# A change to a kernel

A Trainium2 kernel in Tile. Each change is traced through the code before it is run; then its result is given, and at the end why.

## The inputs

From the reference program:

~~~python
D_MODEL = 1024
BATCH = 1
SEQ = 512
DEPTH = 2
GRID_W = 64
CHUNK = 128
EPS = 1e-6
MIX_WIDTH = D_MODEL
RET_HEADS = 8
RET_DH = (MIX_WIDTH // 2) // RET_HEADS
RET_WIDTH = RET_HEADS * RET_DH
ROPE_BASE = 10000.0
NA_HEADS = 8
NA_DH = (MIX_WIDTH // 2) // NA_HEADS
NA_WIDTH = NA_HEADS * NA_DH
NA_WIN_R = 8
NA_WIN_C = 16
NA_QBLK = 16
AB_IN_DIM = 4 * RET_WIDTH + 3 * NA_WIDTH
SSD_INNER = 2 * D_MODEL
SSD_HEADDIM = 64
SSD_HEADS = SSD_INNER // SSD_HEADDIM
SSD_GROUPS = 4
SSD_HPG = SSD_HEADS // SSD_GROUPS
SSD_STATE = 128
SSD_CONV = 5
SSD_XBC = SSD_INNER + 2 * SSD_GROUPS * SSD_STATE
SSD_IN_DIM = SSD_INNER + SSD_XBC + 2 * SSD_HEADS
FFN_DIM = 2816
FFN_CONV = 3
N_EVEN = (DEPTH + 1) // 2
N_ODD = DEPTH // 2
kernel_name = 'hybrid_retention_natten_ssd_encoder'
~~~

The reference program's inputs, by name, type and shape:

~~~text
x: float32 [1, 512, 1024]
norm_mix_pre: float32 [2, 1024]
norm_mix_post: float32 [2, 1024]
norm_ffn_pre: float32 [2, 1024]
norm_ffn_post: float32 [2, 1024]
ab_w_in: float32 [1, 1024, 3584]
ab_ret_decay_logit: float32 [1, 2, 8]
ab_ret_gn_g: float32 [1, 512]
ab_na_rpb: float32 [1, 8, 15, 31]
ab_w_out: float32 [1, 1024, 1024]
c_w_in: float32 [1, 1024, 5184]
c_conv_w: float32 [1, 5, 3072]
c_conv_b: float32 [1, 3072]
c_dt_bias: float32 [1, 2, 32]
c_a_log: float32 [1, 2, 32]
c_d_skip: float32 [1, 32]
c_norm_g: float32 [1, 2048]
c_w_out: float32 [1, 2048, 1024]
ffn_w_up: float32 [2, 1024, 5632]
ffn_conv_w: float32 [2, 3, 5632]
ffn_conv_b: float32 [2, 5632]
ffn_w_down: float32 [2, 2816, 1024]
~~~

## The kernel

This version passes the check below.

~~~python
from contextlib import ExitStack
import concourse.bass as bass
import concourse.tile as tile
from concourse import mybir
from concourse.masks import make_identity
F32 = mybir.dt.float32
R32 = mybir.dt.float32r
BF16 = mybir.dt.bfloat16
AF = mybir.ActivationFunctionType
ALU = mybir.AluOpType
PSUM = bass.MemoryType.PSUM
DRAM = bass.MemoryType.DRAM
P = 128
S = 512
NT = S // P
D = 1024
KD = D // P
EPS = 1e-6
FFN = 2816
NF = FFN // P
class Env:
    def __init__(self, ctx, tc):
        self.tc, self.nc = tc, tc.nc
        nc = self.nc
        pool = lambda name, bufs, **kw: ctx.enter_context(tc.tile_pool(name=name, bufs=bufs, **kw))
        self.const = pool("const", 1)
        self.res = pool("res", 1)
        self.wst = pool("wst", 3)
        self.whi = pool("whi", 4)
        self.wlo = pool("wlo", 4)
        self.gain = pool("gain", 2)
        self.tmp = pool("tmp", 7)
        self.small = pool("small", 6)
        pool("pad", 1).tile([P, 32], F32, name="pad")
        self.mm = pool("mm", 4, space=PSUM)
        self.px = pool("px", 4, space=PSUM)
        self.dram = pool("dram", 1, space=DRAM)
        head = self.const.tile([P, 96 + P], F32, name="head")
        self.ident, self.mhalf = head[:, 96:], head[:, 0:1]
        make_identity(nc, self.ident)
        nc.vector.memset(self.mhalf, -0.5)
        self.x = self.res.tile([P, NT, D], F32, name="x")
        self.xh = self.res.tile([P, KD, S], R32, name="xh")
        self.xl = self.res.tile([P, KD, S], R32, name="xl")
        self.late, self.xs = [], {}
    def wunit(self, src, parts=None):
        nc = self.nc
        st = self.wst.tile([P, 1024], F32, name="wst")
        nc.sync.dma_start(st, src)
        halves = slice(0, 512), slice(512, 1024)
        if parts is None:
            hi, lo = self.whi.tile([P, 1024], R32, name="whi"), self.wlo.tile([P, 1024], R32, name="wlo")
            with self.tc.high_priority(60):
                self.split(hi, lo, st)
            return [(hi[:, c], lo[:, c]) for c in halves]
        with self.tc.high_priority(60):
            for j, c in enumerate(halves):
                self.split(parts[j], parts[j + 2], st[:, c])
        return [(parts[j], parts[j + 2]) for j in range(2)]
    def bcast(self, row):
        g = self.gain.tile([P, D], F32, name="gain")
        self.nc.sync.dma_start(g, row.partition_broadcast(P))
        return g
    def split(self, hi, lo, src):
        self.nc.scalar.copy(hi, src)
        self.nc.vector.tensor_tensor(lo, src, hi.bitcast(F32), op=ALU.subtract)
    def mm3(self, out, lh, ll, rh, rl, first, last):
        mm = self.nc.tensor.matmul
        mm(out, lh, rh, start=first, stop=False)
        mm(out, ll, rh, start=False, stop=False)
        mm(out, lh, rl, start=False, stop=last)
    def together(self, products, inputs):
        for m in products:
            for i in inputs:
                self.tc.add_manual_dep(m.ins, i.ins.name, mybir.DependencyInfo(
                    mybir.DependencyClass.Sync, mybir.DependencyReason.DATA))
    def proj_fm(self, out, w, c0=0, c1=S):
        for k in range(KD):
            hi, lo = w[k // 4]
            c = slice(k % 4 * P, k % 4 * P + P)
            self.mm3(out[:, c0:c1], hi[:, c], lo[:, c],
                     self.xh[:, k, c0:c1], self.xl[:, k, c0:c1], k == 0, k == KD - 1)
    def inv_rms(self, name, a, b=None):
        nc = self.nc
        v = self.small.tile([P, 1], F32, name="v_" + name)
        nc.vector.tensor_scalar(v, a, EPS, b, op0=ALU.add, **({"op1": ALU.add} if b is not None else {}))
        r = self.small.tile([P, 1], F32, name="r_" + name)
        nc.gpsimd.tensor_tensor(r, v, self.mhalf, op=ALU.pow)
        return r
    def sumsq(self, src, n, name):
        s = self.small.tile([P, 1], F32, name=name)
        w = src.shape[-1]
        junk = self.tmp.tile([P, w], BF16, name="junk", tag="tmp")
        self.nc.scalar.activation(junk, src, AF.Square, scale=float(n) ** -0.5, accum_out=s)
        return s
    def norm(self, t, g_pre):
        nc = self.nc
        ss = self.sumsq(self.x[:, t, :], D, "ssx")
        r = self.inv_rms("x", ss)
        self.xs[t] = []
        for h in range(2):
            c = slice(h * 512, (h + 1) * 512)
            xs = self.tmp.tile([P, 512], F32, name="xs", tag="tmp")
            nc.vector.scalar_tensor_tensor(xs, self.x[:, t, c], r, g_pre[:, c], op0=ALU.mult, op1=ALU.mult)
            self.xs[t].append(xs)
    def turn(self, t):
        nc = self.nc
        for h, xs in enumerate(self.xs[t]):
            pt = self.px.tile([P, 4, P], F32, name="pt", tag="px")
            for j in range(4):
                nc.tensor.transpose(pt[:, j], xs[:, j * P:(j + 1) * P], self.ident)
            o = (slice(None), slice(h * 4, h * 4 + 4), slice(t * P, (t + 1) * P))
            self.split(self.xh[o], self.xl[o], pt)
    def post_half(self, st, t, n, ps, g_post, eng=None, m=None):
        nc = self.nc
        s = self.sumsq(ps, D, f"ssm{n}")
        if m is None:
            m = self.tmp.tile([P, 512], F32, name="mg", tag="tmp")
        (eng or nc.vector).tensor_tensor(m, ps, g_post[:, n * 512:(n + 1) * 512], op=ALU.mult)
        st.setdefault(t, []).append((s, m))
    def finish(self, steps, st, done):
        for step in steps.split():
            t = int(step[1])
            if step[0] == "x":
                self.post_norm(st, t)
            elif step[0] == "s":
                done(t)
            elif t in self.xs:
                self.turn(t)
    def flush(self):
        if self.late:
            self.late.pop(0)()
    def post_norm(self, st, t):
        nc = self.nc
        (s0, m0), (s1, m1) = st[t]
        r = self.inv_rms("m", s0, s1)
        for h, m in enumerate((m0, m1)):
            xs = self.x[:, t, h * 512:(h + 1) * 512]
            nc.vector.scalar_tensor_tensor(xs, m, r, xs, op0=ALU.mult, op1=ALU.add)
DOWN = ("x0 s0", "x1 s1 t0", "x2 s2 t1", "x3 s3")
LATE = ("t2", "t3")
def down_tm(E, batches, w_dram, act, g_post, done, extra):
    st, ps = {}, {}
    nk = w_dram.shape[1] * 2
    k0 = [0, 0]
    for b, parts in enumerate(batches):
        last = b == len(batches) - 1
        ws = [(n, k0[n] + 2 * i, w_dram[n, k0[n] // 2 + i]) for n, u in parts for i in range(u)]
        ws = [(n, k, E.wunit(w, extra(i) if last else None)) for i, (n, k, w) in enumerate(ws)]
        for n, u in parts:
            k0[n] += 2 * u
        for t in range(NT):
            tt = slice(t * P, (t + 1) * P)
            for n, k1, w in ws:
                if k1 == 0:
                    late = len(ps) >= NT and last and len(parts) > 1 and t == 0
                    ps[n, t] = (E.px if late else E.mm).tile([P, 512], F32, name="mm", tag="px" if late else "mm")
                for i in range(2):
                    ah, al = act(k1 + i)
                    E.mm3(ps[n, t], ah[:, tt], al[:, tt], *w[i], k1 + i == 0, k1 + i == nk - 1)
                if k1 + 2 == nk:
                    E.post_half(st, t, n, ps[n, t], g_post)
            if last:
                E.finish(DOWN[t], st, done)
    E.late += [lambda s=s: E.finish(s, st, done) for s in LATE]
def ffn(E, w_up, cw, w_down, g_post_row, done):
    nc, tc = E.nc, E.tc
    with ExitStack() as ctx:
        hp = ctx.enter_context(tc.tile_pool(name="ffn_h", bufs=NF))
        cp = ctx.enter_context(tc.tile_pool(name="ffn_c", bufs=1))
        cwt = cp.tile([P, 2, NF, 4], F32, name="cwt")
        nc.sync.dma_start(cwt, cw)
        hs = []
        def conv(ps, s, f):
            w = lambda i: cwt[:, s, f, i:i + 1]
            o = E.tmp.tile([P, S], F32, name=f"cv{s}", tag="tmp")
            nc.scalar.activation(o, ps, AF.Identity, scale=w(1), bias=w(3))
            nc.vector.scalar_tensor_tensor(o[:, 1:], ps[:, :S - 1], w(0), o[:, 1:], op0=ALU.mult, op1=ALU.add)
            nc.vector.scalar_tensor_tensor(o[:, :S - 1], ps[:, 1:], w(2), o[:, :S - 1], op0=ALU.mult, op1=ALU.add)
            return o
        def tail(f, pg, pv):
            g = conv(pg, 0, f)
            nc.scalar.activation(g, g, AF.Gelu_apprx_tanh)
            v = conv(pv, 1, f)
            nc.vector.tensor_tensor(v, g, v, op=ALU.mult)
            h = (hp.tile([P, S], R32, name="hh"), hp.tile([P, S], R32, name="hl"))
            E.split(*h, v)
            hs.append(h)
        extra = lambda i=0: [hp.tile([P, S], R32, name=n) for n in ("hh", "hh", "hl", "hl")]
        w0 = [[E.wunit(w_up[s, f], extra() if 2 * f + s >= 2 else None) for s in range(2)] for f in range(2)]
        p0 = [[E.mm.tile([P, S], F32, name="mm") for s in range(2)] for f in range(2)]
        for c in range(2):
            for i in range(4):
                f, s = i // 2, i % 2
                E.proj_fm(p0[f][s], w0[f][s], c * 256, c * 256 + 256)
                if c == 0 and i in (1, 2):
                    E.flush()
        for f in range(2):
            tail(f, *p0[f])
        for f in range(2, NF):
            ps = []
            for s in range(2):
                w = E.wunit(w_up[s, f])
                ps.append(E.mm.tile([P, S], F32, name="mm"))
                E.proj_fm(ps[-1], w)
            tail(f, *ps)
        g_post = E.bcast(g_post_row)
        batches = [[(0, u)] for u in (2, 2, 2, 2, 2, 1)] + [[(1, u)] for u in (2, 2, 1, 6)]
        down_tm(E, batches, w_down, lambda k: hs[k], g_post, done, lambda i: extra() if i not in (2, 3) else None)
def log1p_exp_neg(E, alloc, z):
    nc = E.nc
    e, s, q, r = (alloc(n) for n in "esqr")
    nc.vector.scalar_tensor_tensor(e, z, -1.0, z, op0=ALU.mult, op1=ALU.min)
    nc.scalar.activation(e, e, AF.Exp)
    nc.vector.tensor_scalar(s, e, 2.0, None, op0=ALU.add)
    nc.vector.reciprocal(s, s)
    nc.vector.tensor_tensor(s, s, e, op=ALU.mult)
    nc.vector.tensor_tensor(q, s, s, op=ALU.mult)
    nc.vector.tensor_scalar(r, q, 2.0 / 15, 2.0 / 13, op0=ALU.mult, op1=ALU.add)
    for c in (11, 9, 7, 5, 3, 1):
        nc.vector.tensor_tensor(r, r, q, op=ALU.mult)
        nc.vector.tensor_scalar(r, r, 2.0 / c, None, op0=ALU.add)
    nc.vector.tensor_tensor(r, r, s, op=ALU.mult)
    return r
NPAIR = 4
TOEP = S + 3 * P
NA_PAIRS = ((0, 1), (2, 3), (1, 2), (3, 4), (5, 6), (4, 5), (6, 7))
NA_BLK = ((0, 0, 1), (1, 2, 3), (3, 3, 4), (4, 5, 6))
NA_KIND = (0, 1, 1, 2)
OUT_ORDER = (1, 0, 6, 4, 5, 2, 3, 7)
PAIRS = (
    "nq rq rk nk rg d s1 s0 a0 a1 v0 w0 s3 s2 a2 a3 v2 w1 w2 n w3 o",
    "rq rk nk nq rg d s1 s0 a0 a1 v0 s3 w0 s2 a2 a3 v2 w1 w2 w3 o n",
    "rq rk nk nq rg d s1 s0 a0 a1 v0 w0 s2 a2 s3 a3 w1 w2 v2 n w3 o",
    "rq rk rg nk nq d s1 s0 s2 a0 a1 v0 a2 a3 s3 v2 w1 w2 w0 n w3 o",
)
def mixer0(E, w0, w_v, w_fm, tabs, dist_d, logit, gn, bias, w_out, g_post_row, done):
    nc, tc = E.nc, E.tc
    with ExitStack() as ctx:
        pool = lambda name, bufs: ctx.enter_context(tc.tile_pool(name=name, bufs=bufs))
        one, two, sd, bp = pool("m0", 1), pool("m0b", 2), pool("m0s", 7), pool("m0n", 2)
        rot = one.tile([P, 2, S], F32, name="rot")
        nc.sync.dma_start(rot, tabs)
        dist = one.tile([P, TOEP], F32, name="dist")
        nc.sync.dma_start(dist, dist_d)
        bones = one.tile([P, P], F32, name="bones")
        nc.vector.memset(bones, 0.0)
        for h in range(2):
            nc.vector.memset(bones[h * 64:h * 64 + 64, h * 64:h * 64 + 64], 1.0 / 64)
        zg = one.tile([P, 48], F32, name="zg")
        z, gnt = zg[:, :16], zg[:, 16:16 + NPAIR]
        nc.sync.dma_start(z, logit.partition_broadcast(P))
        nc.sync.dma_start(gnt, gn)
        lp = log1p_exp_neg(E, lambda n: one.tile([P, 16], F32, name="lp_" + n), z)
        lg = one.tile([P, 2, 8], F32, name="lg")
        lgv = lg.rearrange("p a b -> p (a b)")
        nc.vector.scalar_tensor_tensor(lgv, z, 0.0, lp, op0=ALU.min, op1=ALU.subtract)
        nc.vector.tensor_scalar(lg[:, 1], lg[:, 1], -1.0, None, op0=ALU.mult)
        rv = one.tile([P, NT, 512], F32, name="rv")
        nvd = E.dram.tile([8, 64, 512], F32, name="nvd")
        for s in range(2):
            ps = [E.mm.tile([P, 512], F32, name="mm") for _ in range(NT)]
            for u in range(4):
                w = w0.pop(0) if w0 else E.wunit(w_v[s, u])
                for t in range(NT):
                    tt = slice(t * P, (t + 1) * P)
                    for i in range(2):
                        k = 2 * u + i
                        E.mm3(ps[t], E.xh[:, k, tt], E.xl[:, k, tt], *w[i], k == 0, k == KD - 1)
            for t in range(NT):
                if s == 0:
                    pv = ps[t].rearrange("p (h d) -> p h d", h=8)
                    mu = E.small.tile([P, 8], F32, name="mu")
                    nc.vector.tensor_reduce(mu, pv, axis=mybir.AxisListType.X, op=ALU.add)
                    nc.vector.scalar_tensor_tensor(
                        rv[:, t].rearrange("p (h d) -> p h d", h=8),
                        mu.rearrange("p (h o) -> p h o", o=1).broadcast_to([P, 8, 64]), -1.0 / 64, pv,
                        op0=ALU.mult, op1=ALU.add)
                else:
                    nv = E.tmp.tile([P, 512], F32, name="nv", tag="tmp")
                    nc.scalar.copy(nv, ps[t])
                    nc.sync.dma_start(nvd[2 * t:2 * t + 2].rearrange("r c d -> (r c) d"), nv)
        nvt = []
        for i, pr in enumerate(NA_PAIRS):
            v = one.tile([P, 512], F32, name=f"nvt{i}")
            for j, g in enumerate(pr):
                nc.sync.dma_start(v[j * 64:j * 64 + 64], nvd[:, g * 8:g * 8 + 8])
            nvt.append(v)
        cat = [one.tile([P, S], F32, name=f"cat{i}") for i in range(KD)]
        def stack(nm, src):
            ts = []
            for h in range(2):
                t = one.tile([P] + list(src.shape[1:]), R32, name=f"{nm}{h}")
                a, b = slice(h * 64, h * 64 + 64), slice(64 - h * 64, 128 - h * 64)
                nc.scalar.copy(t[a], src[a])
                nc.vector.tensor_tensor(t[b], src[a], t[a].bitcast(F32), op=ALU.subtract)
                ts.append(t)
            return ts
        lows = {}
        zero = E.tmp.tile([P, S], F32, name="zero", tag="tmp")
        nc.gpsimd.memset(zero, 0.0)
        for nm in ("rq", "nk"):
            lows[nm] = [one.tile([P, S], R32, name=f"{nm}l{h}") for h in range(2)]
            for h in range(2):
                b = slice(64 - h * 64, 128 - h * 64)
                nc.scalar.copy(lows[nm][h][b], zero[b])
        def twice(nm, src, scale=1.0):
            ts, ls = [], lows[nm]
            for h in range(2):
                t = one.tile([P, S], R32, name=f"{nm}{h}")
                a, b = slice(h * 64, h * 64 + 64), slice(64 - h * 64, 128 - h * 64)
                nc.scalar.activation(t[a], src[a], AF.Copy, scale=scale)
                nc.vector.scalar_tensor_tensor(ls[h][a], src[a], scale, t[a].bitcast(F32), op0=ALU.mult, op1=ALU.subtract)
                nc.scalar.activation(t[b], src[a], AF.Copy, scale=scale)
                ts.append(t)
            return ts, ls
        def project(p, o, nm):
            i = ("rk", "rq", "rg", "nq", "nk").index(nm)
            w = E.wunit(w_fm[i, p])
            ps = E.mm.tile([P, S], F32, name="mm")
            E.proj_fm(ps, w)
            if i < 2:
                a = E.tmp.tile([P, S], F32, name="ra", tag="tmp")
                b = E.tmp.tile([P, S], F32, name="rb", tag="tmp")
                nc.scalar.activation(a, ps, AF.Copy, scale=1.0 if i else 0.125)
                for j in range(4):
                    nc.sync.dma_start(b[32 * j:32 * j + 32], a[32 * (j ^ 1):32 * (j ^ 1) + 32])
                nc.gpsimd.tensor_tensor(b, b, rot[:, 1], op=ALU.mult)
                nc.vector.tensor_tensor(a, a, rot[:, 0], op=ALU.mult)
                nc.vector.tensor_tensor(a, a, b, op=ALU.add)
                o[nm] = (twice if i else stack)(nm, a)
            elif i == 2:
                o[nm] = two.tile([P, S], F32, name=nm)
                nc.scalar.activation(o[nm], ps, AF.Silu)
            elif i == 3:
                o[nm] = stack(nm, ps.rearrange("p (r b c) -> p b r c", r=8, b=4))
            else:
                o[nm] = twice(nm, ps, 0.125)
        def decays(p, o):
            o["toep"] = []
            for h in range(2):
                t = two.tile([P, TOEP], F32, name="toep")
                c = 2 * p + h
                nc.vector.tensor_scalar(t, dist, lg[:, 1, c:c + 1], None, op0=ALU.mult)
                nc.vector.scalar_tensor_tensor(t, dist, lg[:, 0, c:c + 1], t, op0=ALU.mult, op1=ALU.min)
                nc.scalar.activation(t, t, AF.Exp)
                o["toep"].append(t)
        def ret_scores(p, o, i):
            o["sd", i] = []
            for h in range(2):
                ps = E.px.tile([P, S], F32, name="sc", tag="px")
                kt, (qt, ql) = o["rk"][h][:, i * P:(i + 1) * P], o["rq"]
                nc.tensor.matmul(ps, kt, qt[h], start=True, stop=False)
                nc.tensor.matmul(ps, kt, ql[h], start=False, stop=True)
                m = sd.tile([P, S], F32, name="sd", tag="sd")
                w = nc.vector.tensor_tensor(m, ps, o["toep"][h][:, 384 - i * P:384 - i * P + S], op=ALU.mult)
                o["sd", i].append((m, w))
        def ret_values(p, o, i):
            if i == 0:
                o["ry"] = E.px.tile([P, S], F32, name="y", tag="px")
            ms, ws = [], []
            with tc.high_priority(150):
                for j in (i, i + 1):
                    for h in range(2):
                        c = (2 * p + h) * 64
                        m, w = o["sd", j][h]
                        ms.append(nc.tensor.matmul(o["ry"][h * 64:h * 64 + 64], rv[:, j, c:c + 64], m,
                                                   start=j == 0, stop=j == NT - 1))
                        ws.append(w)
            E.together(ms, ws)
        def ret_norm(p, o):
            y = o["ry"]
            sq = sd.tile([P, S], F32, name="sq", tag="sd")
            nc.scalar.activation(sq, y, AF.Square)
            vp = E.px.tile([P, S], F32, name="var", tag="px")
            nc.tensor.matmul(vp, bones, sq, start=True, stop=True)
            rs = sd.tile([P, S], F32, name="rs", tag="sd")
            nc.vector.tensor_scalar(rs, vp, EPS, None, op0=ALU.add)
            nc.scalar.activation(rs, rs, AF.Sqrt)
            nc.vector.reciprocal(rs, rs)
            nc.gpsimd.tensor_tensor(rs, rs, o["rg"], op=ALU.mult)
            nc.vector.scalar_tensor_tensor(cat[p], y, gnt[:, p:p + 1], rs, op0=ALU.mult, op1=ALU.mult)
        groups = lambda ap: ap.rearrange("p (r g c) -> p g r c", r=8, g=8)
        def nb_softmax(p, o, i):
            h, bb = i // 2, i % 2
            if bb == 0:
                o["bt", h] = bp.tile([P, 3, 256], F32, name="nbias")
                nc.sync.dma_start(o["bt", h], bias[2 * p + h])
            ps = E.px.tile([P, 2, 256], F32, name="sc", tag="px")
            e = sd.tile([P, 2, 256], F32, name="e", tag="sd")
            mx = E.small.tile([P, 2], F32, name="mx")
            sm = E.small.tile([P, 2], F32, name="sm")
            for j in range(2):
                b = 2 * bb + j
                g0 = NA_BLK[b][0]
                pj = ps[:, j].rearrange("p (g r c) -> p g r c", g=4, r=8)
                qt, (kt, kl) = o["nq"][h].rearrange("p b r c -> p b (r c)")[:, b], o["nk"]
                nc.tensor.matmul(pj, qt, groups(kt[h])[:, g0:g0 + 4], start=True, stop=False)
                nc.tensor.matmul(pj, qt, groups(kl[h])[:, g0:g0 + 4], start=False, stop=True)
                nc.vector.tensor_tensor_reduce(e[:, j], ps[:, j], o["bt", h][:, NA_KIND[b]], op0=ALU.add, op1=ALU.max,
                                               scale=1.0, scalar=-3e38, accum_out=mx[:, j:j + 1])
            nc.vector.tensor_scalar(mx, mx, -1.0, None, op0=ALU.mult)
            for j in range(2):
                nc.scalar.activation(e[:, j], e[:, j], AF.Exp, bias=mx[:, j:j + 1], accum_out=sm[:, j:j + 1])
            nc.vector.reciprocal(sm, sm)
            for j in range(2):
                nc.vector.tensor_scalar(e[:, j], e[:, j], sm[:, j:j + 1], None, op0=ALU.mult)
            o["e", i] = e
        def nb_weights(p, o, i):
            pt = E.px.tile([P, 2, 2, P], F32, name="pt", tag="px")
            for j in range(2):
                for k in range(2):
                    nc.tensor.transpose(pt[:, j, k], o["e", i][:, j, k * P:(k + 1) * P], E.ident)
            o["w", i] = sd.tile([P, 2, 2, P], F32, name="w", tag="sd")
            (nc.scalar.copy if i % 2 else nc.vector.tensor_copy)(o["w", i], pt)
        def nb_values(p, o):
            y = E.px.tile([P, 4, P], F32, name="y", tag="px")
            for b in range(4):
                for i in range(2):
                    for h in range(2):
                        c = (2 * p + h) * 64
                        nc.tensor.matmul(y[h * 64:h * 64 + 64, b], nvt[NA_BLK[b][1 + i]][:, c:c + 64],
                                         o["w", 2 * h + b // 2][:, b % 2, i], start=i == 0, stop=i == 1)
            nc.scalar.copy(cat[4 + p].rearrange("p (r b c) -> p b r c", r=8, b=4),
                           y.rearrange("p b (r c) -> p b r c", r=8))
        os = [{} for _ in range(NPAIR)]
        for p in range(NPAIR):
            for step in PAIRS[p].split():
                q = p + (step[0] == "+")
                step = step.strip("+")
                if step in ("rk", "rq", "nq", "nk", "rg"):
                    project(q, os[q], step)
                else:
                    f = dict(d=decays, s=ret_scores, v=ret_values, n=ret_norm, a=nb_softmax, w=nb_weights, o=nb_values)
                    f[step[0]](q, os[q], *map(int, step[1:]))
        for k in OUT_ORDER:
            E.split(E.xh[:, k], E.xl[:, k], cat[k])
        g_post = E.bcast(g_post_row)
        dead = (), ("rk0", "rk1", "rq0", "rq1"), ("rql0", "rql1", "nq0", "nq1"), ("nk0", "nk1", "nkl0", "nkl1"), (), ()
        extra = lambda i: [one.tile([P, S], R32, name="x", tag=t) for t in dead[i]] or None
        down_tm(E, ([(0, 2)], [(0, 2), (1, 4)]), w_out, lambda i: (E.xh[:, OUT_ORDER[i]], E.xl[:, OUT_ORDER[i]]), g_post, done, extra)
NG = 4
HPG = 8
SSD_H = NG * HPG
SLOTS = (
    "G s0 s1 t6 t7 s2 i0 h0 t8 t9 S h1 p0 i1 n0 h2 h4 h3 p1 i2 n6 n1 h5 n7 i3 n9 p2 N n3 n4 n2 n5 h6 h7 p3 n8 r N",
    "s0 G s1 s2 h0 i0 i1 o0 h1 h2 o1 p0 h4 h3 p1 h5 i2 n0 n1 p2 n6 n3 h6 n7 n2 n9 N i3 n8 h7 p3 n4 r n5 N",
    "G s0 s1 o0 h2 o1 s2 h0 h1 i1 i0 p0 h3 p1 h4 i2 n0 h5 N n1 n3 p2 n2 n4 i3 h6 h7 p3 n5 r N",
    "t9 G h0 s0 s1 o0 t8 h4 s2 h2 i0 t6 o1 t7 S h1 h3 p0 i1 p1 i2 i3 h5 p2 h6 h7 p3",
)
TAIL = ("x0 s0", "x1 s1", "x2 s2 t0", "x3 s3 t1")
def mixer1(E, w_dt, w_fm, cw, dtc, cols, mask, w_out, g_post_row, done):
    nc, tc = E.nc, E.tc
    C = P
    H, H2 = SSD_H, 2 * SSD_H
    with ExitStack() as ctx:
        pool = lambda name, bufs: ctx.enter_context(tc.tile_pool(name=name, bufs=bufs))
        one, two, four = pool("m1", 1), pool("m1b", 2), pool("m1d", 4)
        few = pool("m1s", 1)
        few.tile([P, 32], F32, name="pad")
        cwt = few.tile([P, NG, 6, 6], F32, name="cwt")
        nc.sync.dma_start(cwt, cw)
        um = one.tile([P, P], F32, name="um")
        nc.sync.dma_start(um, mask)
        col = few.tile([P, 2, 4 * NG], F32, name="col")
        nc.sync.dma_start(col, cols)
        mean = few.tile([P, 1], F32, name="mean")
        nc.vector.memset(mean, 1.0 / 512)
        xd = E.dram.tile([NT, P, D], F32, name="xd")
        for t in range(NT):
            nc.sync.dma_start(xd[t], E.x[:, t, :])
        tok = one.tile([P, 3, NT, H2], F32, name="tok")
        ddt = one.tile([P, NT, H], F32, name="ddt")
        etot = one.tile([P, H2, NT], F32, name="etot")
        pd = E.dram.tile([H2, S], F32, name="pd")
        yd = E.dram.tile([H2, S], F32, name="yd")
        def steps():
            st = E.wst.tile([P, 512], F32, name="wst")
            nc.sync.dma_start(st, w_dt)
            wh = E.whi.tile([P, 512], R32, name="whi")
            wl = E.wlo.tile([P, 512], R32, name="wlo")
            E.split(wh, wl, st)
            ps = E.mm.tile([P, S], F32, name="mm")
            for k in range(KD):
                c = slice(k * H2, k * H2 + H2)
                E.mm3(ps[:H2], wh[:, c], wl[:, c], E.xh[:, k], E.xl[:, k], k == 0, k == KD - 1)
            bc = few.tile([P, 2], F32, name="bc")
            nc.sync.dma_start(bc, dtc)
            nc.scalar.activation(bc[:, 1:2], bc[:, 1:2], AF.Exp)
            nc.vector.tensor_scalar(bc[:, 1:2], bc[:, 1:2], -1.0, None, op0=ALU.mult)
            half = lambda name: E.tmp.tile([P, 256], F32, name=name, tag="tmp")
            chunks = lambda ap: ap.rearrange("p (c l) -> p c l", c=2)
            z, la, pf, tm = half("z"), half("la"), half("pf"), half("tm")
            for i in range(2):
                nc.scalar.activation(z[i * H2:i * H2 + H2], ps[:H2, i * 256:i * 256 + 256], AF.Identity,
                                     bias=bc[:H2, 0:1])
            with tc.tile_pool(name="lp", bufs=1) as lpp:
                dt = lpp.tile([P, 256], F32, name="dt")
                sw = lpp.tile([P, 256], F32, name="sw")
                ysc = lpp.tile([P, 256], F32, name="ysc")
                msk = half("msk")
                lp = log1p_exp_neg(E, lambda n: lpp.tile([P, 256], F32, name="lp_" + n), z)
                nc.vector.scalar_tensor_tensor(dt, z, 0.0, lp, op0=ALU.max, op1=ALU.add)
                nc.vector.tensor_scalar(la, dt, bc[:, 1:2], None, op0=ALU.mult)
                nc.vector.memset(msk, 1.0)
                nc.vector.memset(chunks(msk)[:, :, 0:1], 0.0)
                nc.vector.tensor_tensor_scan(pf, msk, la, 0.0, op0=ALU.mult, op1=ALU.add)
                ones = lpp.tile([P, P], F32, name="ones")
                diag = lpp.tile([P, 2, P], F32, name="diag")
                tot = lpp.tile([P, 2, 1], F32, name="tot")
                nc.vector.tensor_copy(tot, chunks(pf)[:, :, C - 1:C])
                for i in range(2):
                    r = slice(i * H2 + H, i * H2 + H2)
                    nc.vector.tensor_tensor(pf[r], pf[r], la[r], op=ALU.subtract)
                nc.vector.tensor_tensor(chunks(tm), tot.broadcast_to([P, 2, C]), chunks(pf), op=ALU.subtract)
                et = lpp.tile([P, 2], F32, name="et")
                nc.scalar.activation(et, tot.rearrange("p c o -> p (c o)"), AF.Exp)
                nc.vector.memset(ones, 1.0)
                for c in range(2):
                    nc.vector.tensor_scalar(diag[:, c], E.ident, et[:, c:c + 1], None, op0=ALU.mult)
                pe = E.px.tile([P, 2, P], F32, name="pe", tag="px")
                nc.tensor.matmul(pe.rearrange("p c n -> p (c n)"), ones, diag.rearrange("p c n -> p (c n)"),
                                 start=True, stop=True)
                nc.scalar.copy(etot.rearrange("p h (i c) -> p c i h", i=2), pe.rearrange("p c (i h) -> p c i h", i=2))
                for i in range(2):
                    r = slice(i * H2, i * H2 + H2)
                    nc.sync.dma_start(pd[:, i * 256:i * 256 + 256], pf[r])
                    f, b = slice(i * H2, i * H2 + H), slice(i * H2 + H, i * H2 + H2)
                    nc.scalar.activation(ysc[f], pf[f], AF.Exp)
                    nc.scalar.activation(ysc[b], tm[b], AF.Exp)
                    nc.scalar.activation(sw[f], tm[f], AF.Exp)
                    nc.scalar.activation(sw[b], pf[b], AF.Exp)
                    nc.sync.dma_start(yd[:, i * 256:i * 256 + 256], ysc[r])
                nc.vector.tensor_tensor(sw, sw, dt, op=ALU.mult)
                for i, s in enumerate((pf, dt, sw)):
                    pt = E.px.tile([P, 2, 2, H2], F32, name="pt", tag="px")
                    for c in range(2):
                        nc.tensor.transpose(pt[:, c].rearrange("p i h -> p (i h)"), s[:, c * C:(c + 1) * C], E.ident)
                    nc.scalar.copy(tok[:, i].rearrange("p (i c) h -> p c i h", i=2), pt)
            nc.vector.tensor_tensor(ddt, tok[:, 1, :, :H], tok[:, 1, :, H:], op=ALU.subtract)
        def rows(i, dr, g, c):
            o = dr * H + g * HPG
            return tok[:, i, c, o:o + HPG].rearrange("p (h o) -> p h o", o=1).broadcast_to([P, HPG, 64])
        hv = lambda ap: ap.rearrange("p (h d) -> p h d", h=HPG)
        def to_tok(src, dst):
            pt = E.px.tile([P, NT, P], F32, name="pt", tag="px")
            for c in range(NT):
                nc.tensor.transpose(pt[:, c], src[:, c * C:(c + 1) * C], E.ident)
            nc.scalar.copy(dst, pt)
        def project(o, i, ps=None):
            g = o["g"]
            if ps is None:
                w = E.wunit(w_fm[g, i])
                ps = E.mm.tile([P, S], F32, name="mm")
                E.proj_fm(ps, w)
            if i >= 6:
                r = four.tile([P, S], F32, name="z")
                o["silu"].append((r, ps, i))
                return
            r = (one if i == 0 else two if i == 1 else four).tile(
                [P, S], F32, name="bf" if i == 0 else "cf" if i == 1 else "xf")
            wc = lambda j: cwt[:, g, i, j:j + 1]
            nc.scalar.activation(r, ps, AF.Identity, scale=wc(2), bias=wc(5))
            for j, d in ((1, 1), (3, -1), (0, 2), (4, -2)):
                a, b = (slice(d, None), slice(0, S - d)) if d > 0 else (slice(0, S + d), slice(-d, None))
                nc.vector.scalar_tensor_tensor(r[:, a], ps[:, b], wc(j), r[:, a], op0=ALU.mult, op1=ALU.add)
            o["silu"].append((r, r, i))
        def silus(o):
            r, src, i = o["silu"][-1]
            lead = nc.scalar.activation(r, src, AF.Silu)
            with tc.issue_after(lead.ins):
                for r, src, _ in o["silu"][:-1]:
                    nc.scalar.activation(r, src, AF.Silu)
            for r, _, i in o["silu"]:
                o["t"][i] = r
                if i == 0:
                    o["bt"] = one.tile([P, NT, P], F32, name="bt")
                    to_tok(r, o["bt"])
                elif 2 <= i < 6:
                    if "x" not in o:
                        o["x"] = two.tile([P, NT, 512], F32, name="xt")
                    to_tok(r, o["x"][:, :, (i - 2) * P:(i - 1) * P])
            o["silu"] = []
        def products(o):
            pg = E.px.tile([P, NT, P], F32, name="pg", tag="px")
            for c in range(NT):
                cc = slice(c * C, (c + 1) * C)
                nc.tensor.matmul(pg[:, c], o["t"][0][:, cc], o["t"][1][:, cc], start=True, stop=True)
            o["gt"] = one.tile([P, NT, P], F32, name="gt")
            nc.scalar.copy(o["gt"], pg)
        def state(o, dr, i):
            g = o["g"]
            c = i if dr == 0 else NT - 1 - i
            xs = E.tmp.tile([P, 512], F32, name="xs", tag="tmp")
            nc.vector.tensor_tensor(hv(xs), hv(o["x"][:, c]), rows(2, dr, g, c), op=ALU.mult)
            ps = E.px.tile([P, 512], F32, name="st", tag="px")
            nc.tensor.matmul(ps, o["bt"][:, c], xs, start=True, stop=True)
            ns = one.tile([P, 512], F32, name=f"state{dr}{i}")
            if i == 0:
                nc.scalar.copy(ns, ps)
            else:
                h = dr * H + g * HPG
                nc.vector.tensor_tensor(hv(ns), hv(o["st"][dr, i - 1]), etot[:, h:h + HPG, c:c + 1].broadcast_to([P, HPG, 64]),
                                        op=ALU.mult)
                nc.vector.tensor_tensor(ns, ps, ns, op=ALU.add)
            o["st"][dr, i] = ns
        def head(o, j):
            g = o["g"]
            h = g * HPG + j
            pb = [three.tile([P, S], F32, name="pb", bufs=3) for _ in range(2)]
            for dr in range(2):
                nc.sync.dma_start(pb[dr], pd[dr * H + h].partition_broadcast(P))
            e = three.tile([P, NT, C], F32, name="e")
            ds = ys.tile([P, NT, C], F32, name="ds")
            for c in range(NT):
                cc = slice(c * C, (c + 1) * C)
                nc.scalar.activation(e[:, c], pb[0][:, cc], AF.Identity, scale=-1.0, bias=tok[:, 0, c, h:h + 1])
                nc.vector.scalar_tensor_tensor(e[:, c], pb[1][:, cc], tok[:, 0, c, H + h:H + h + 1], e[:, c],
                                               op0=ALU.subtract, op1=ALU.max)
                nc.scalar.activation(ds[:, c], um, AF.Identity, scale=ddt[:, c, h:h + 1], bias=tok[:, 1, c, H + h:H + h + 1])
            nc.scalar.activation(e, e, AF.Exp, scale=-1.0)
            nc.vector.tensor_tensor(e, e, o["gt"], op=ALU.mult)
            o["m"][j] = e, nc.vector.tensor_tensor(e, e, ds, op=ALU.mult)
        def inter(o, q):
            g = o["g"]
            ysc = E.gain.tile([P, 2, S], F32, name="gain")
            for j in range(2):
                nc.sync.dma_start(ysc[j * 64:j * 64 + 64],
                                  yd.rearrange("(r h) s -> h r s", r=2)[g * HPG + 2 * q + j].partition_broadcast(64))
            y = ys.tile([P, S], F32, name="y")
            d, x = col[:, 0, g * 4 + q:g * 4 + q + 1], o["t"][2 + q]
            for dr in range(2):
                pi = E.px.tile([P, 3, C], F32, name="pi", tag="px")
                for i in range(NT - 1):
                    c = i + 1 if dr == 0 else NT - 2 - i
                    nc.tensor.matmul(pi[:, c - 1 + dr], o["st"][dr, i][:, q * P:(q + 1) * P],
                                     o["t"][1][:, c * C:(c + 1) * C], start=True, stop=True)
                cc = slice(C, S) if dr == 0 else slice(0, S - C)
                ti = E.tmp.tile([P, 384], F32, name="ti", tag="tmp")
                nc.vector.tensor_tensor(ti, pi.rearrange("p c l -> p (c l)"), ysc[:, dr, cc], op=ALU.mult)
                if dr == 0:
                    nc.vector.tensor_scalar(y[:, :C], x[:, :C], d, None, op0=ALU.mult)
                    nc.vector.scalar_tensor_tensor(y[:, cc], x[:, cc], d, ti, op0=ALU.mult, op1=ALU.add)
                else:
                    nc.vector.tensor_tensor(y[:, cc], y[:, cc], ti, op=ALU.add)
            o["yi"][q] = y
        def pair(o, q):
            f = o["g"] * 4 + q
            y = o["yi"][q]
            py = E.px.tile([P, S], F32, name="py", tag="px")
            ms = [o["m"][2 * q + j] for j in range(2)]
            for c in range(NT):
                for j in range(2):
                    E.together([nc.tensor.matmul(py[j * 64:j * 64 + 64, c * C:(c + 1) * C],
                                                 o["x"][:, c, (2 * q + j) * 64:(2 * q + j + 1) * 64], ms[j][0][:, c],
                                                 start=True, stop=True)], [w for _, w in ms])
            nc.vector.tensor_tensor(y, py, y, op=ALU.add)
            nc.vector.tensor_tensor(y, y, o["t"][6 + q], op=ALU.mult)
            sq = (last if q == 0 else E.tmp).tile([P, S], F32, name="sq", tag="ssq" if q == 0 else "tmp")
            nc.scalar.activation(sq, y, AF.Square)
            if q == 0:
                o["sq"] = sq
            else:
                nc.gpsimd.tensor_tensor(o["sq"], o["sq"], sq, op=ALU.add)
            yh, yl = four.tile([P, S], R32, name="yh"), four.tile([P, S], R32, name="yl")
            nc.scalar.activation(yh, y, AF.Identity, scale=col[:, 1, f:f + 1])
            nc.vector.scalar_tensor_tensor(yl, y, col[:, 1, f:f + 1], yh.bitcast(F32), op0=ALU.mult, op1=ALU.subtract)
            o["y"].append((yh, yl))
        def rms(o):
            pss = E.px.tile([P, NT], F32, name="pss", tag="px")
            for c in range(NT):
                nc.tensor.matmul(pss[:, c:c + 1], o["sq"][:, c * C:(c + 1) * C], mean, start=True, stop=True)
            ss = few.tile([P, NT], F32, name="ss", bufs=2)
            nc.vector.tensor_scalar(ss, pss, EPS, None, op0=ALU.add)
            o["r"] = few.tile([P, NT], F32, name="rg", bufs=2)
            nc.gpsimd.tensor_tensor(o["r"], ss, E.mhalf.broadcast_to([P, NT]), op=ALU.pow)
        def out_mm(o, t, ws):
            ps = E.mm.tile([P, 512], F32, name="mm")
            tt = slice(t * P, (t + 1) * P)
            for k in range(4):
                yh, yl = o["y"][k]
                E.mm3(ps, yh[:, tt], yl[:, tt], *ws[k], k == 0, k == 3)
            return ps
        def out_tile(o, n, t, ws, fin=None, ps=None):
            g = o["g"]
            ns = slice(n * 512, n * 512 + 512)
            if ps is None:
                ps = out_mm(o, t, ws)
            acc, r = E.x[:, t, ns], o["r"][:, t:t + 1]
            if g == 0:
                nc.scalar.activation(acc, ps, AF.Identity, scale=r)
            elif g < NG - 1:
                nc.vector.scalar_tensor_tensor(acc, ps, r, acc, op0=ALU.mult, op1=ALU.add)
            else:
                m = three.tile([P, 512], F32, name="m", tag="e")
                nc.vector.scalar_tensor_tensor(m, ps, r, acc, op0=ALU.mult, op1=ALU.add)
                nc.sync.dma_start(acc, xd[t, :, ns])
                fin(t, n, m)
        def out(o, n):
            ws = E.wunit(w_out[o["g"], n, 0]) + E.wunit(w_out[o["g"], n, 1])
            for t in range(NT):
                out_tile(o, n, t, ws)
        gs = [dict(g=g, t={}, st={}, m={}, yi={}, y=[], silu=[]) for g in range(NG)]
        def tiles(o, *ii):
            for i in ii:
                project(o, i)
            silus(o)
        w0 = [E.wunit(w_fm[0, i]) for i in range(3)]
        p0 = [E.mm.tile([P, S], F32, name="mm") for _ in range(3)]
        for c in range(2):
            for i, (w, ps) in enumerate(zip(w0, p0)):
                E.proj_fm(ps, w, c * 256, c * 256 + 256)
                if c == 0 and i > 0:
                    E.flush()
        for i in range(3):
            project(gs[0], i, p0[i])
        steps()
        three, ys, last = pool("m1e", 5), pool("m1y", 2), pool("m1f", 1)
        tiles(gs[0], 3)
        tiles(gs[0], 4, 5)
        for g, o in enumerate(gs):
            nx = gs[g + 1] if g + 1 < NG else None
            for step in SLOTS[g].split():
                a, i = step[0], int(step[1:] or 0)
                if a == "G":
                    products(o)
                elif a == "o":
                    out(gs[g - 1], i)
                elif a == "s":
                    state(o, 0, i)
                    state(o, 1, i)
                elif a == "h":
                    head(o, i)
                elif a == "i":
                    inter(o, i)
                elif a == "p":
                    pair(o, i)
                elif a == "r":
                    rms(o)
                elif a == "t":
                    project(o, i)
                elif a == "n":
                    project(nx, i)
                else:
                    silus(o if a == "S" else nx)
        g_post = E.bcast(g_post_row)
        st = {}
        def fin(t, n, m):
            E.post_half(st, t, n, m, g_post, None, four.tile([P, 512], F32, name="mg", tag="z"))
        t4 = lambda pool, tags: [pool.tile([P, 512], R32, name="wo", tag=t) for t in tags]
        xt = two.tile([P, 4, 512], R32, name="wo", tag="xt")
        ws = [E.wunit(w_out[NG - 1, 0, 0]) + E.wunit(w_out[NG - 1, 0, 1]),
              E.wunit(w_out[NG - 1, 1, 0], t4(one, ("state00", "state10", "state01", "state11"))) + E.wunit(w_out[NG - 1, 1, 1], [xt[:, i] for i in range(4)])]
        first = [out_mm(gs[-1], 0, ws[n]) for n in range(2)]
        rms(gs[-1])
        for t in range(NT):
            for n in range(2):
                out_tile(gs[-1], n, t, ws[n], fin, first[n] if t == 0 else None)
            E.finish(TAIL[t], st, done)
        E.late += [lambda s=s: E.finish(s, st, done) for s in LATE]
def trunk(tc, x, norms, ab, ssd, ffns, out):
    nc = tc.nc
    with ExitStack() as ctx:
        E = Env(ctx, tc)
        w0 = []
        for t in range(NT):
            nc.sync.dma_start(E.x[:, t, :], x[t * P:(t + 1) * P])
            if t == 0:
                g0 = E.bcast(norms[0, 0])
            else:
                w0.append(E.wunit(ab[0][0, len(w0)]))
        for t in range(NT):
            E.norm(t, g0)
            E.turn(t)
        def then(row):
            g = []
            def done(t):
                if not g:
                    g.append(E.bcast(row))
                E.norm(t, g[0])
            return done
        def store(t):
            E.xs.pop(t, None)
            for h in range(2):
                c = slice(h * 512, h * 512 + 512)
                nc.sync.dma_start(out[t * P:(t + 1) * P, c], E.x[:, t, c])
        mixer0(E, w0, *ab, norms[0, 1], then(norms[0, 2]))
        ffn(E, *ffns[0], norms[0, 3], then(norms[1, 0]))
        mixer1(E, *ssd, norms[1, 1], then(norms[1, 2]))
        ffn(E, *ffns[1], norms[1, 3], store)
        while E.late:
            E.flush()
def _cols(w):
    f = w.shape[1]
    return w.reshape(KD, P, f // P, P).transpose(2, 1, 0, 3).reshape(f // P, P, 1024)
def _rows(w, order=None):
    k, n = w.shape
    w = w.reshape(k // P, P, n // 512, 512)
    if order is not None:
        w = w[list(order)]
    return w.reshape(k // 256, 2, P, n // 512, 512).transpose(3, 0, 2, 1, 4).reshape(n // 512, k // 256, P, 1024)
def _rotary_tables(np):
    half = 32
    inv = np.float32(1.0) / np.float32(10000.0) ** (np.arange(half, dtype=np.float32) / np.float32(half))
    ang = np.arange(S, dtype=np.float32)[:, None] * inv[None].astype(np.float32)
    c, s = np.cos(ang).T.astype(np.float32), np.sin(ang).T.astype(np.float32)
    return np.stack([np.concatenate([c, c, c, c]), np.concatenate([-s, s, -s, s])], 1)
def _na_bias(np, rpb):
    r = np.arange(8)
    out = np.empty((8, P, 3, 256), np.float32)
    for kind, blk in enumerate((0, 1, 3)):
        qc = 16 * blk + np.arange(16)
        kc = min(max(16 * blk - 8, 0), 32) + np.arange(32)
        cs = np.clip(qc - 8, 0, 48)
        valid = (kc[None] >= cs[:, None]) & (kc[None] < cs[:, None] + 16)
        dc = np.clip(kc[None] - qc[:, None], -15, 15) + 15
        dr = r[None] - r[:, None] + 7
        b = rpb[:, dr[:, None, :, None], dc[None, :, None, :]]
        b = np.where(valid[None, None, :, None, :], b, np.float32(-1e30))
        out[:, :, kind] = b.reshape(8, 8, 16, 8, 4, 8).transpose(0, 1, 2, 4, 3, 5).reshape(8, P, 256)
    return out
def _layouts(np, i):
    a = {"x": i["x"][0]}
    a["norms"] = np.stack([i[n] for n in ("norm_mix_pre", "norm_mix_post", "norm_ffn_pre", "norm_ffn_post")], 1)
    w = i["ab_w_in"][0]
    c = lambda j: w[:, 512 * j:512 * j + 512]
    a["ab_v"] = np.stack([_rows(c(2))[0], _rows(c(6))[0]])
    a["ab_fm"] = np.stack([_cols(c(j)) for j in (1, 0, 3, 4, 5)])
    a["ab_rot"] = _rotary_tables(np)
    a["ab_dist"] = np.arange(TOEP, dtype=np.float32)[None] - 384 - np.arange(P, dtype=np.float32)[:, None]
    a["ab_logit"] = i["ab_ret_decay_logit"][0].reshape(16)
    a["ab_gn"] = i["ab_ret_gn_g"][0].reshape(NPAIR, P).T
    a["ab_bias"] = _na_bias(np, i["ab_na_rpb"][0])
    a["ab_out"] = _rows(i["ab_w_out"][0], OUT_ORDER)
    w = i["c_w_in"][0]
    wz, wx, wb, wc, wd = w[:, :2048], w[:, 2048:4096], w[:, 4096:4608], w[:, 4608:5120], w[:, 5120:]
    a["c_dt"] = wd.reshape(KD, P, 2 * SSD_H).transpose(1, 0, 2).reshape(P, 512)
    a["c_fm"] = np.stack([np.concatenate([_cols(wb[:, P * g:P * g + P]), _cols(wc[:, P * g:P * g + P]),
                                          _cols(wx[:, 512 * g:512 * g + 512]), _cols(wz[:, 512 * g:512 * g + 512])])
                          for g in range(NG)])
    cw = np.concatenate([i["c_conv_w"][0], i["c_conv_b"][0][None]])
    xw, bw, cw = cw[:, :2048].reshape(6, NG, 4, P), cw[:, 2048:2560].reshape(6, NG, 1, P), cw[:, 2560:].reshape(6, NG, 1, P)
    a["c_cw"] = np.concatenate([bw, cw, xw], 2).transpose(3, 1, 2, 0)
    a["c_dtc"] = np.tile(np.stack([i["c_dt_bias"][0].reshape(-1), i["c_a_log"][0].reshape(-1)], 1), (2, 1))
    d = np.repeat(i["c_d_skip"][0].reshape(4 * NG, 2), 64, 1)
    a["c_cols"] = np.stack([d.T, i["c_norm_g"][0].reshape(4 * NG, P).T], 1)
    a["c_mask"] = np.triu(np.ones((P, P), np.float32))
    a["c_out"] = np.stack([_rows(i["c_w_out"][0][512 * g:512 * g + 512]) for g in range(NG)])
    for l in range(2):
        w = i["ffn_w_up"][l]
        a[f"f{l}_up"] = np.stack([_cols(w[:, s * FFN:(s + 1) * FFN]) for s in range(2)])
        cw = np.concatenate([i["ffn_conv_w"][l], i["ffn_conv_b"][l][None]])
        a[f"f{l}_cw"] = cw.reshape(4, 2, NF, P).transpose(3, 1, 2, 0)
        a[f"f{l}_down"] = _rows(i["ffn_w_down"][l])
    return {n: np.ascontiguousarray(v) for n, v in a.items()}
def build(tc, ap, out):
    trunk(
        tc, ap["x"], ap["norms"],
        [ap["ab_" + n] for n in ("v", "fm", "rot", "dist", "logit", "gn", "bias", "out")],
        [ap["c_" + n] for n in ("dt", "fm", "cw", "dtc", "cols", "mask", "out")],
        [[ap[f"f{l}_{n}"] for n in ("up", "cw", "down")] for l in range(2)],
        out,
    )
def kernel(**inputs):
    import numpy as np
    import concourse.bacc as bacc
    from concourse.bass_utils import run_bass_kernel_spmd
    arrays = _layouts(np, {n: np.asarray(v) for n, v in inputs.items()})
    nc = bacc.Bacc("TRN2", target_bir_lowering=False, num_devices=1, dynamic_dma_scratch_size=1024)
    ap, feed = {}, {}
    for n, v in arrays.items():
        feed["in_" + n] = v
        ap[n] = nc.dram_tensor("in_" + n, v.shape, mybir.dt.from_np(v.dtype), kind="ExternalInput").ap()
    out = nc.dram_tensor("out_0", (S, D), F32, kind="ExternalOutput").ap()
    with tile.TileContext(nc) as tc:
        build(tc, ap, out)
    r = run_bass_kernel_spmd(nc, [feed], core_ids=[0])
    return r.results[0]["out_0"].reshape(1, S, D)
~~~

## The check

Each version is built for the chip and then run in the instruction-level simulator with its race detector on. The run must end, and the outputs must be finite and agree with the reference within bounds. A version can fail by a data race, a semaphore race, a deadlock, NaN or inf, wrong values, a read of memory that it has not written, or a refusal by the build. The simulator fills memory that was never written with NaN and refuses most reads of bytes that still belong to an earlier tile. Tile gives a tile its slot at its first write; tiles of one tag take their slots in the order in which the code first writes them, while other ready work may be reordered; a deadlock over slots is found when the kernel is built.

## Change 1, to the kernel above

~~~diff
--- before.py
+++ after.py
@@ -6,6 +6,7 @@
 F32 = mybir.dt.float32
 R32 = mybir.dt.float32r
 BF16 = mybir.dt.bfloat16
+U32 = mybir.dt.uint32
 AF = mybir.ActivationFunctionType
 ALU = mybir.AluOpType
 PSUM = bass.MemoryType.PSUM
@@ -469,8 +470,7 @@
         xd = E.dram.tile([NT, P, D], F32, name="xd")
         for t in range(NT):
             nc.sync.dma_start(xd[t], E.x[:, t, :])
-        tok = one.tile([P, 3, NT, H2], F32, name="tok")
-        ddt = one.tile([P, NT, H], F32, name="ddt")
+        tok = one.tile([P, 2, NT, H2], F32, name="tok")
         etot = one.tile([P, H2, NT], F32, name="etot")
         pd = E.dram.tile([H2, S], F32, name="pd")
         yd = E.dram.tile([H2, S], F32, name="yd")
@@ -484,7 +484,7 @@
             for k in range(KD):
                 c = slice(k * H2, k * H2 + H2)
                 E.mm3(ps[:H2], wh[:, c], wl[:, c], E.xh[:, k], E.xl[:, k], k == 0, k == KD - 1)
-            bc = few.tile([P, 2], F32, name="bc")
+            bc = few.tile([P, 3], F32, name="bc")
             nc.sync.dma_start(bc, dtc)
             nc.scalar.activation(bc[:, 1:2], bc[:, 1:2], AF.Exp)
             nc.vector.tensor_scalar(bc[:, 1:2], bc[:, 1:2], -1.0, None, op0=ALU.mult)
@@ -532,12 +532,15 @@
                     nc.scalar.activation(sw[b], pf[b], AF.Exp)
                     nc.sync.dma_start(yd[:, i * 256:i * 256 + 256], ysc[r])
                 nc.vector.tensor_tensor(sw, sw, dt, op=ALU.mult)
-                for i, s in enumerate((pf, dt, sw)):
+                ex = lpp.tile([P, 256], F32, name="lp_e")
+                nc.vector.tensor_scalar(ex, dt, 1e-20, None, op0=ALU.max)
+                nc.scalar.activation(ex, ex, AF.Ln)
+                nc.vector.scalar_tensor_tensor(ex, pf, bc[:, 2:3], ex, op0=ALU.mult, op1=ALU.add)
+                for i, s in enumerate((ex, sw)):
                     pt = E.px.tile([P, 2, 2, H2], F32, name="pt", tag="px")
                     for c in range(2):
                         nc.tensor.transpose(pt[:, c].rearrange("p i h -> p (i h)"), s[:, c * C:(c + 1) * C], E.ident)
                     nc.scalar.copy(tok[:, i].rearrange("p (i c) h -> p c i h", i=2), pt)
-            nc.vector.tensor_tensor(ddt, tok[:, 1, :, :H], tok[:, 1, :, H:], op=ALU.subtract)
         def rows(i, dr, g, c):
             o = dr * H + g * HPG
             return tok[:, i, c, o:o + HPG].rearrange("p (h o) -> p h o", o=1).broadcast_to([P, HPG, 64])
@@ -592,7 +595,7 @@
             g = o["g"]
             c = i if dr == 0 else NT - 1 - i
             xs = E.tmp.tile([P, 512], F32, name="xs", tag="tmp")
-            nc.vector.tensor_tensor(hv(xs), hv(o["x"][:, c]), rows(2, dr, g, c), op=ALU.mult)
+            nc.vector.tensor_tensor(hv(xs), hv(o["x"][:, c]), rows(1, dr, g, c), op=ALU.mult)
             ps = E.px.tile([P, 512], F32, name="st", tag="px")
             nc.tensor.matmul(ps, o["bt"][:, c], xs, start=True, stop=True)
             ns = one.tile([P, 512], F32, name=f"state{dr}{i}")
@@ -607,20 +610,16 @@
         def head(o, j):
             g = o["g"]
             h = g * HPG + j
-            pb = [three.tile([P, S], F32, name="pb", bufs=3) for _ in range(2)]
+            pb = [three.tile([P, NT, C], F32, name="pb", bufs=5) for _ in range(2)]
             for dr in range(2):
                 nc.sync.dma_start(pb[dr], pd[dr * H + h].partition_broadcast(P))
+            for dr in range(2):
+                for c in range(NT):
+                    nc.scalar.activation(pb[dr][:, c], pb[dr][:, c], AF.Exp, scale=1.0 - 2 * dr,
+                                         bias=tok[:, 0, c, dr * H + h:dr * H + h + 1])
+            nc.vector.copy_predicated(pb[1], um.bitcast(U32).rearrange("p (o l) -> p o l", o=1).broadcast_to([P, NT, C]), pb[0])
             e = three.tile([P, NT, C], F32, name="e")
-            ds = ys.tile([P, NT, C], F32, name="ds")
-            for c in range(NT):
-                cc = slice(c * C, (c + 1) * C)
-                nc.scalar.activation(e[:, c], pb[0][:, cc], AF.Identity, scale=-1.0, bias=tok[:, 0, c, h:h + 1])
-                nc.vector.scalar_tensor_tensor(e[:, c], pb[1][:, cc], tok[:, 0, c, H + h:H + h + 1], e[:, c],
-                                               op0=ALU.subtract, op1=ALU.max)
-                nc.scalar.activation(ds[:, c], um, AF.Identity, scale=ddt[:, c, h:h + 1], bias=tok[:, 1, c, H + h:H + h + 1])
-            nc.scalar.activation(e, e, AF.Exp, scale=-1.0)
-            nc.vector.tensor_tensor(e, e, o["gt"], op=ALU.mult)
-            o["m"][j] = e, nc.vector.tensor_tensor(e, e, ds, op=ALU.mult)
+            o["m"][j] = e, nc.vector.tensor_tensor(e, pb[1], o["gt"], op=ALU.mult)
         def inter(o, q):
             g = o["g"]
             ysc = E.gain.tile([P, 2, S], F32, name="gain")
@@ -841,7 +840,8 @@
     cw = np.concatenate([i["c_conv_w"][0], i["c_conv_b"][0][None]])
     xw, bw, cw = cw[:, :2048].reshape(6, NG, 4, P), cw[:, 2048:2560].reshape(6, NG, 1, P), cw[:, 2560:].reshape(6, NG, 1, P)
     a["c_cw"] = np.concatenate([bw, cw, xw], 2).transpose(3, 1, 2, 0)
-    a["c_dtc"] = np.tile(np.stack([i["c_dt_bias"][0].reshape(-1), i["c_a_log"][0].reshape(-1)], 1), (2, 1))
+    sign = np.repeat(np.array([-1, 1], np.float32), SSD_H)
+    a["c_dtc"] = np.tile(np.stack([i["c_dt_bias"][0].reshape(-1), i["c_a_log"][0].reshape(-1), sign], 1), (2, 1))
     d = np.repeat(i["c_d_skip"][0].reshape(4 * NG, 2), 64, 1)
     a["c_cols"] = np.stack([d.T, i["c_norm_g"][0].reshape(4 * NG, P).T], 1)
     a["c_mask"] = np.triu(np.ones((P, P), np.float32))
~~~

### Trace

1. Hunks in order.
 - `U32` is added as a dtype name.
 - `tok` goes from 3 planes to 2, and `ddt` (pool `m1`) goes away.
 - `bc` goes from [P,2] to [P,3] and is filled from `dtc`.
 - In `steps`, a new `ex` (tag `lp_e`, pool `lp`) holds sign·pf + ln(max(dt, 1e-20)). The transposed set becomes `(ex, sw)`, and the `ddt` subtraction is removed.
 - `state` reads plane 1 instead of plane 2.
 - In `head`, `pb` is reshaped to [P,NT,C] with bufs 3 → 5. Eight Exp activations run in place, then `copy_predicated`, then one multiply into `e`. `ds` (pool `m1y`) is gone.
 - The host's `c_dtc` gets a sign column.

2. Planes of `tok`. Plane 0 is now `ex` and plane 1 is `sw`. The remaining readers are `rows(1, dr, g, c)` in `state`, which wants sw, and `tok[:, 0, c, dr * H + h...]` in `head`, which wants ex. No line reads plane 2 or `ddt` any more. The copy `tok[:, i]` runs for i = 0, 1 and fills both planes. Closed.

3. Sign column. `np.repeat([-1, 1], 32)` has 64 entries. Stacked with the two reshaped vectors it gives (64,3), and the tiling gives (128,3), matching `bc`. Rows 0..31 and 64..95 are forward and get -1; rows 32..63 and 96..127 are backward and get +1. That agrees with `r = slice(i * H2 + H, i * H2 + H2)` for the backward rows. All factors are float32. `bc[:, 1:2]` is changed in place and column 2 is left alone. Tile orders the column-2 read after the DMA.

4. Tag `lp_e`, bufs 1. `log1p_exp_neg` wrote its `e` under the same name, and that tile's last read is `tensor_tensor(s, s, e, ...)`. The returned tile is `lp_r`, which is a different tag. So `ex` takes the slot after a read that precedes it in program order and depends on nothing later. There is no cycle. `dt` is still intact when `ex` reads it, because `sw` is multiplied into its own tile.

5. Formula, forward. The old exponent for source m and target l was min(pf0[l] - pf0[m], pf1[m] - pf1[l]), multiplied by dt_f for l ≥ m and dt_b for l < m. The new dr = 0 term has scale 1.0 and bias -pf0[m] + ln dt_f[m], so its Exp is dt_f·exp(pf0[l] - pf0[m]). The dr = 1 term has scale -1.0 and bias +pf1[m] + ln dt_b[m], so it gives dt_b·exp(pf1[m] - pf1[l]). `um` is `np.triu` with the row as m, so it is nonzero where l ≥ m, and there `pb[0]` replaces `pb[1]`. Wanted entries match on the diagonal as well. For m = 0 every l comes from dr = 0; for m = 127 only l = 127 does; for m = 64, l = 0..63 come from dr = 1.

6. Is the mask operand legal? `um.bitcast(U32)` has bits 0x3F800000 or 0, which is nonzero or zero under either a raw or a converted test. The broadcast has step 0 over NT, giving [P,4,128] like both data operands. All operands are in SBUF and start at partition 0, so the start-partition rule for `CopyPredicated` in the Trainium skill's "VectorE: DVE Perf Modes" is met. Element sizes are 4 bytes throughout. Bits of `pb[1]` that are not replaced were written by its own activations.

7. Space. `pb` is 2048 B per slot, so two more slots add 4096 B to `m1e`. `ds` had two 2048 B slots in `m1y`, so 4096 B leave. `tok` shrinks by 1024 B and `ddt` frees 512 B. In `lp` no tag is added. `bc` grows by 4 B plus any padding. Net growth is not positive.

8. Slots and deadlock. Each head first writes two `pb` tiles, then `e`. The `pb` pair is released by the multiply, which needs an `e` slot. `e` has 5 slots and is held until `pair`. In SLOTS[0] the order is h0 h1 p0, then h2 h4 h3 p1, then h5 p2, then h6 h7 p3. At p1 the live tiles are heads 2, 4 and 3, so at most 3. In SLOTS[3] it is h0 h4 h2 h1 p0, which is 4 live, then h3 p1 with heads 4, 2 and 3. The fifth slot is never exceeded by a later head needed for a pair. With 5 `pb` slots, head n+2 needs one slot of an earlier head, whose multiply has its `e` slot. No cycle forms. The removed `ds` ring carried waits only for itself.

9. Ordering. The activations in place follow the DMA, the predicated copy follows all eight, and the multiply follows the copy. Tile tracks all of these as accesses to the same tiles. `o["m"][j]` still keeps (tile, last writer), so `E.together` waits on the instruction that completes `e`.

10. Ln. The clamp at 1e-20 keeps Ln finite, and softplus is non-negative. Rounding of the bias is of the order of rounding |pf|, as the earlier difference had. Values on the wanted side stay within tolerance.

11. Unwanted side. The old code took the max of both negated exponents before the Exp, so Exp saw only non-positive arguments. The new code applies Exp to all 128×128 entries of each chunk. For dr = 0 and l < m, pf0[l] - pf0[m] is the positive sum of dt·exp(a_log) over up to 127 steps. At l = 0, m = 127 with a mean product of 0.7, the argument is about 89, beyond fp32's limit of about 88.7 before ln dt is added. A decay rate of 16 with dt 0.1 gives about 203, which is +inf. The same holds for dr = 1 and l > m.

12. Does the predicated copy hide it? In `e` yes: it copies selected elements and multiplies nothing by zero, so an inf in `pb[0]` at l < m is not taken and one in `pb[1]` at l ≥ m is overwritten. The infinities still stand in `pb` as activation results, which is an inf on the way. The distribution of `a_log` and `dt_bias` is not printed, so the size rests on ordinary SSD values, and only quite small dt·A (mean below about 0.7) stays clear.

13. Weighing. Layout, signs, mask, slots, space and dependencies all close. The remaining hazard is the unclamped Exp on the discarded triangle. With 64 head-direction rows and chunks of 128, an overflow in at least one is more likely than not, and it would be met at the first such `head` activation. The forecast is a non-finite intermediate. A pass stays quite possible if decays are mild or discarded infinities are not counted.

Verdict before the run: it produces NaN or inf (chance of passing: 45 in 100).

### Result

The version produced NaN or inf.

~~~text
NonfiniteError: dt.float32@pb_6005_set:[[512, 128], [1, 128]]_acted has 635 nonfinite elements, 3.875732421875%
~~~

## Trying a fix

Step 11 found this fault. The message's `pb` view `[[512, 128], [1, 128]]` is one 128 by 128 chunk written by `head`'s in-place `AF.Exp`. Its 635 nonfinite elements are 3.8757% of 16384. The message does not show which `dr` it was. Selection must precede Exp.

~~~diff
--- before.py
+++ after.py
@@ -616,7 +616,8 @@
             for dr in range(2):
                 for c in range(NT):
-                    nc.scalar.activation(pb[dr][:, c], pb[dr][:, c], AF.Exp, scale=1.0 - 2 * dr,
+                    nc.scalar.activation(pb[dr][:, c], pb[dr][:, c], AF.Identity, scale=1.0 - 2 * dr,
                                          bias=tok[:, 0, c, dr * H + h:dr * H + h + 1])
             nc.vector.copy_predicated(pb[1], um.bitcast(U32).rearrange("p (o l) -> p o l", o=1).broadcast_to([P, NT, C]), pb[0])
+            nc.scalar.activation(pb[1], pb[1], AF.Exp)
             e = three.tile([P, NT, C], F32, name="e")
             o["m"][j] = e, nc.vector.tensor_tensor(e, pb[1], o["gt"], op=ALU.mult)
~~~

`Identity` leaves finite exponents in both `pb` tiles. After `copy_predicated`, `pb[1]` holds only wanted ones, each a non-positive decay plus ln dt, so one Exp stays finite. No tile, slot or byte is added, and the multiply still writes `e` last. The remaining risks are `copy_predicated` with the broadcast uint32 mask, whose result the first run may not have reached, and rounding of the Ln bias. Both look small. Chance of passing: 88 in 100.

The patched version passed the check.

The run confirms that selecting before the Exp clears the check in the simulator; the patched version was not run on a chip. The patch cures the fault for the check, and keeps the two-plane `tok`, the Ln bias and the predicated select. It gives up Exp fused with the bias, so each head has one more activation. "Selection must precede Exp" is too strong: a bound on the argument would keep it finite as well.

## Why change 1 failed

The check lists NaN or inf as a failure, and the message shows that this covers an intermediate tile, not only an output. Before the change, `op1=ALU.max` combined the negated exponents of both directions before `nc.scalar.activation(e, e, AF.Exp, scale=-1.0)`, so Exp saw no positive argument. By the code, `copy_predicated` takes no discarded inf and multiplies nothing by it, so a chip's output would likely be unharmed (not run).

On a chip. Only the checker objects to this; by the code and the pages no harm to the result on a chip follows (not run).

The trace in hindsight. The forecast before the first run, a non-finite intermediate, was right. Steps 11 and 12 decided it and hold.

Step 8 is false in "h0 h4 h2 h1 p0, which is 4 live, then h3 p1": `SLOTS[3]` prints `h1 h3 p0`, so five `e` tiles are live before `p0`, exactly the five `e` slots of `m1e`. Step 8 is also false in "The `pb` pair is released by the multiply": the multiply reads only `pb[1]`, and the last use of `pb[0]` is `copy_predicated`, which needs no `e` slot. Its conclusion still holds.

The size of the decays in steps 11 to 13 was a guess, since `setup_inputs` is not printed; the result settles that they overflow. The patched version keeps the sign column, `lp_e`, the mask and the slots and passes, which closes those doubts for the simulator.

To carry over. When a change moves Exp ahead of a min, max or select, bound its argument over every entry computed, the discarded ones included, because this check rejects an inf even in an intermediate that is later thrown away.
